# A change to a kernel

A Trainium2 kernel in raw Bass. Each change is traced through the code before it is run; then its result is given, and at the end why.

## The inputs

From the reference program:

~~~python
D_MODEL = 1024
BATCH = 1
SEQ = 512
DEPTH = 2
GRID_W = 64
CTX_LEN = 256
N_EVEN = (DEPTH + 1) // 2
N_ODD = DEPTH // 2
RMS_EPS = 1e-6
POOL_WIDTH = D_MODEL // 2
POOL_WINDOWS = (2, 4, 8, 16)
POOL_GROUP = POOL_WIDTH // len(POOL_WINDOWS)
HG_WIDTH = D_MODEL // 2
HG_HEAD_DIM = 128
HG_HEADS = HG_WIDTH // HG_HEAD_DIM
HG_CHUNK = 64
AB_IN = POOL_WIDTH + 5 * HG_WIDTH
AB_MIX = POOL_WIDTH + HG_WIDTH
ATT_HEAD_DIM = 128
ATT_HEADS = D_MODEL // ATT_HEAD_DIM
ATT_KV_HEADS = 2
ATT_GROUP = ATT_HEADS // ATT_KV_HEADS
ATT_IN = (ATT_HEADS + 2 * ATT_KV_HEADS) * ATT_HEAD_DIM
Q_BLOCK = 128
ROPE_THETA = 10000.0
FFN_HIDDEN = ((8 * D_MODEL + 3 * 256 - 1) // (3 * 256)) * 256
F32 = jnp.float32
N_A_LAYERS = DEPTH // 2
N_B_LAYERS = DEPTH - N_A_LAYERS
GATED_NORM_EPS = 1e-5
SSM_EXPAND = 2
SSM_D_INNER = SSM_EXPAND * D_MODEL
SSM_HEAD_DIM = 64
SSM_N_HEADS = SSM_D_INNER // SSM_HEAD_DIM
SSM_N_GROUPS = 8
SSM_D_STATE = 128
SSM_CONV = 4
SSM_CHUNK = 128
FFN_DIM = 2816
def setup_inputs(seed=0):
    out = dict(first_inputs(seed))
    for name, value in second_inputs(seed + 1).items():
        if name != "x":
            out[name + "_2"] = value
    return out
def setup_inputs(seed=0):
    import zlib
    import numpy as np
    out = dict(_drawn_inputs(seed))
    spreads = {}
    factors = {'norm_g': 2.796,
     'hg_lower': 8.0,
     'hg_onorm_g': 8.0,
     'att_qnorm_g': 8.0,
     'att_knorm_g': 8.0,
     'a_norm_2': 4.427,
     'ssm_conv_b_2': 4.906,
     'ssm_d_2': 200.0,
     'ssm_norm_2': 6.759,
     'kv_norm_2': 8.0,
     'b_norm_2': 8.0,
     'ffn_norm_2': 6.104}
    for name, (base, spread) in spreads.items():
        noise = np.random.default_rng([zlib.crc32(name.encode()), seed]).standard_normal(out[name].shape)
        drawn = base * np.exp(spread * noise) if base else spread * noise
        out[name] = __import__('jax').numpy.asarray(drawn.astype(out[name].dtype))
    for name, factor in factors.items():
        out[name] = (out[name] * factor).astype(out[name].dtype)
    return out
~~~

## The kernel

This version passes the check below. Parts that the changes do not touch are left out, as marked.

~~~python
import numpy as np
import concourse.bass as bass
from concourse import mybir
from contextlib import ExitStack
P = 128
D = 1024
ND = D // P
TL, TC = 512, 256
TA = TL + TC
HID = 2816
NH = HID // P
EPS = 1e-6
GEPS = 1e-5
RAW, SPL = 4, 2
KC = 11
# ... lines 16 to 19 left out
LEVELS = (1, 2, 4, 8, 16, 32, 64)
DI = 2048
NG = 8
NSH = 32
SCALE = float(P) ** -0.5
NEG = -1e30
VEC = {}
# ... lines 27 to 33 stand in the diff
CST = {}
_n = 0
# ... lines 36 to 41 left out
LN_EXP = "natural_log_exp_and_others"
def upto(taken, n, seed=0):
    return taken[0], taken[1] + n + seed
class Counts:
    def __init__(self, make):
        self.make, self.sems, self.at = make, {}, {}
    def take(self, name, n):
        if name not in self.sems:
            self.sems[name], self.at[name] = self.make(name), 0
# ... lines 51 to 57 stand in the diff
    ctx = ExitStack()
    with ctx:
# ... lines 60 to 69 left out
        K = 1024
# ... lines 71 to 80 left out
        vec = seq("vec", [P, NVEC])
        ones = seq("ones", [P, P])
        ident = seq("ident", [P, P])
        ssd_mask = seq("ssd_mask", [P, P])
        mods = [seq(f"mods{l}", [P, 2, 48]) for l in range(2)]
        gains = [seq(f"gains{l}", [P, 2, 4, ND]) for l in range(2)]
        epsv = seq("epsv", [P, 4])
        small = seq("small", [P, 64])
        rstd = seq("rstd", [P, TL])
        o_xc = o
        xc = seq("xc", [P, ND, TC])
        A0 = o
        two = [ctx.enter_context(nc.psum_tensor(f"two{i}", [P, 1024], f32)) for i in range(4)]
        ps = [two[i // 2][:, 512 * (i % 2):512 * (i % 2) + 512] for i in range(8)]
        def V(name, i=0, n=1):
            a, w = VEC[name]
            return vec[:, a + i:a + i + n]
# ... lines 98 to 100 left out
        def arena(name, shape, off, dt=f32):
            return at(name, shape, A0 + off, dt)
# ... lines 103 to 109 left out
        wk = [arena(f"wk{i}", [P, TL], 120 * K + 2 * K * i) for i in range(4)]
        c_hi = arena("c_hi", [P, ND, TC], 32 * K, f32r)
        c_lo = arena("c_lo", [P, ND, TC], 40 * K, f32r)
        cnt = Counts(lambda n: ctx.enter_context(nc.semaphore(n)))
# ... lines 114 to 118 left out
        const_in = cnt.take("const_in", 0)[0]
# ... lines 120 to 124 left out
        def astep(ins):
            steps["act"] += 1
            ins.then_inc(act_step, 1)
            nc.scalar.wait_ge(act_step, steps["act"])
        def vstep(ins):
            steps["dve"] += 1
            ins.then_inc(dve_step, 1)
            nc.vector.wait_ge(dve_step, steps["dve"])
        sent = {}
        def sig(eng, ins, taken, n=1):
            sent[taken] = sent.get(taken, 0) + n
            ins.then_inc(taken[0], n)
            eng.wait_ge(*upto(taken, sent[taken]))
        progress = {"chunk": 0, "tile": 0, "phase_in": 0}
        phases = []
        class Phase:
            def __init__(self):
                phases.append(self)
            def sp(self, sp): pass
            def pool(self, pool): pass
            def act(self, act): pass
            def dve(self, dve): pass
            def pe(self, pe): pass
# ... lines 148 to 150 left out
        class Side:
# ... lines 152 to 154 left out
            def act(self, act, i, q): pass
            def dve(self, dve, i, q): pass
# ... lines 157 to 169 stand in the diff
                self.per = RAW // parts
# ... lines 171 to 206 left out
            def pe(self, pe):
# ... lines 208 to 210 left out
                def first_pair():
                    pe.wait_ge(split_done, RAW + self.chunk0 + SPL)
                    lat = (self.rhs, lambda n: ps[self.bank(n)][:, 0:self.t])
                    sides = [lat, (self.ctx_rhs, self.ctx_out)] if self.ctx_rhs is not None and not self.ctx_from else [lat]
# ... lines 215 to 221 stand in the diff
                                last = nc.tensor.matmul(out_(n), w_lo[n][:, k], hi, start=False, stop=k == self.kt - 1)
                                if k == self.kt - 1 and rhs is sides[-1][0]:
                                    last.then_inc(chunk_done, 1)
                def turn(i, a):
# ... lines 226 to 228 left out
                    for n in range(SPL if head else 0, self.per):
                        bank = self.bank(n)
# ... lines 231 to 275 left out
            def out(self, n):
                return ps[self.bank(n)][:, 0:self.t]
            def ctx_out(self, n):
                return ps[4 + n][:, 0:TC]
# ... lines 280 to 282 left out
        class OutGemm(Phase):
# ... lines 284 to 289 left out
                self.chunk0, self.tile0 = progress["chunk"], progress["tile"]
# ... lines 291 to 301 left out
            def out(self, t):
                return ps[self.banks[t % len(self.banks)]][:, 0:self.t]
            def ctx_out(self, t):
                return ps[self.ctx_banks[t % len(self.ctx_banks)]][:, 0:TC]
# ... lines 306 to 355 left out
            def act(self, act):
                for t in range(ND):
                    self.tail.act(self, act, t)
                    self.side.act(act, t, 0)
                self.tail.act_end(act)
            def dve(self, dve):
                for t in range(ND):
# ... lines 363 to 427 stand in the diff
                    if k < ND:
                        nc.vector.scalar_tensor_tensor(wk[k % 2][:], y[:, k], self.gain(k), rstd[:], ALU.mult, ALU.mult).then_inc(self.scaled[0], 1)
                    if k >= 1:
                        dve.wait_ge(*upto(self.scaled, k))
# ... lines 432 to 483 stand in the diff
                super().__init__()
# ... lines 485 to 490 left out
            def act(self, act):
# ... lines 492 to 499 left out
                astep(nc.scalar.activation(self.dst[:, 0:self.t], ps[6][:, 0:self.t], ACT.Ln, scale=1.0 / self.count,
                                           bias=epsv[:, self.eps:self.eps + 1]))
                sig(nc.scalar, nc.scalar.activation(self.dst[:, 0:self.t], self.dst[:, 0:self.t], ACT.Exp, scale=-0.5), self.rstd_ready)
            def pe(self, pe):
                for k in range(self.nt):
                    pe.wait_ge(self.sq_ready[0], self.sq_ready[1] + k + 1)
# ... lines 506 to 513 stand in the diff
                self.done = (self.lo_ready[0], self.lo_ready[1] + nt)
            def tile_ready(self, k):
                return (self.lo_ready[0], self.lo_ready[1] + k + 1)
            def dve(self, dve):
                dve.wait_ge(*self.rms.done)
                if self.gate:
# ... lines 520 to 526 stand in the diff
                        dve.wait_ge(self.hi_ready[0], self.hi_ready[1] + q + 1)
                        src, hi = wk[q % 2][:, 0:self.t], self.hi(q).bitcast(f32)
                        if self.shift:
                            ins = nc.vector.scalar_tensor_tensor(self.lo(q), src, self.shift(q), hi, ALU.add, ALU.subtract)
                        else:
                            ins = nc.vector.tensor_tensor(self.lo(q), src, hi, ALU.subtract)
                        sig(nc.vector, ins, self.lo_ready)
            def act(self, act):
                for k in range(self.nt):
                    act.wait_ge(self.scaled[0], self.scaled[1] + k + 1)
                    bias = self.shift(k) if self.shift else 0.0
                    sig(nc.scalar, nc.scalar.activation(self.hi(k), wk[k % 2][:, 0:self.t], ACT.Identity, bias=bias), self.hi_ready)
        class Residual(Phase):
            def __init__(self, xt, yt, nt, t, gain, rms, gate=None):
                super().__init__()
                self.x, self.y, self.nt, self.t, self.gain, self.rms, self.gate = xt, yt, nt, t, gain, rms, gate
                self.scaled, self.added = cnt.take("y_scaled", nt), cnt.take("x_added", nt)
# ... lines 544 to 559 left out
        ada_used = cnt.take("ada_used", 0)[0]
        ada_in = [cnt.take(f"ada_in{i}", 0)[0] for i in range(2)]
        class AdaBufs:
            def __init__(self, name, off):
                self.raw = [arena(f"{name}_raw{i}", [P, D], off + 4 * K * i) for i in range(2)]
                self.c = arena(f"{name}_c", [P, 2, D], off + 8 * K)
                self.junk = [arena(f"{name}_junk{i}", [P, D], off + (16 + 4 * i) * K) for i in range(2)]
        class AdaC(Phase):
            def __init__(self, bufs, gate):
                super().__init__()
                self.bufs, self.gate = bufs, gate
                self.c_in, self.c_ready = cnt.take("c_in", 32), cnt.take("c_ready", 1)
            def sp(self, sp):
                if self.gate:
                    sp.wait_ge(*self.gate)
                for v in range(2):
                    sp.dma_start(self.bufs.c[:, v], cvec[v:v + 1, :].to_broadcast([P, D])).then_inc(self.c_in[0], 16)
            def act(self, act):
                act.wait_ge(*upto(self.c_in, 32))
                sig(nc.scalar, nc.scalar.activation(self.bufs.c[:, :], self.bufs.c[:, :], ACT.Silu), self.c_ready)
            def dve(self, dve):
# ... lines 581 to 587 stand in the diff
            def chunk(self, dve, n, pairs, j):
                dve.wait_ge(ada_in[j], 16 * (pairs + 1))
# ... lines 590 to 603 stand in the diff
                        self.rows.chunk(dve, self.first + self.per * i + q, (self.rows.m0 + self.first) // 2 + (self.per // 2) * i + q // 2, q % 2)
# ... lines 605 to 607 left out
        class RowsSide(Side):
# ... lines 609 to 650 left out
            def dve(self, dve, i, q):
                for p in (3 * i, 3 * i + 1) if q == 0 else (3 * i + 2,):
                    for j in range(2 if p < 24 else 0):
# ... lines 654 to 657 left out
                        nc.vector.scalar_tensor_tensor(row_junk[:], raw[:], 1.0, two[2][:], ALU.mult, ALU.mult,
                                                       accum_out=mods[1][:, 0, n:n + 1]).then_inc(self.used[0], 1)
                        nc.vector.scalar_tensor_tensor(raw[:], raw[:], 1.0, two[3][:], ALU.mult, ALU.mult,
                                                       accum_out=mods[1][:, 1, n:n + 1]).then_inc(self.used[0], 1)
# ... lines 662 to 667 stand in the diff
                self.sq, self.sum, self.c_rstd = cnt.take("cn_sq", 1), cnt.take("cn_sum", 1), cnt.take("c_rstd", 1)
                self.scaled, self.hi, self.lo = cnt.take("cn_scaled", ND), cnt.take("cn_hi", ND), cnt.take("cn_lo", ND)
                self.done = upto(self.lo, ND)
            def act(self, act, t, q):
# ... lines 672 to 674 left out
                if t == 1:
                    act.wait_ge(*upto(self.sum, 1))
                    astep(nc.scalar.activation(rstd_c[:], ps[1][:, 0:TC], ACT.Ln, bias=epsv[:, 0:1]))
                    nc.scalar.activation(rstd_c[:], rstd_c[:], ACT.Exp, scale=-0.5).then_inc(self.c_rstd[0], 1)
# ... lines 679 to 685 stand in the diff
                    for k in range(ND):
                        last = nc.tensor.matmul(ps[1][:, 0:TC], ones[:], ch_sq[:, k], start=k == 0, stop=k == ND - 1)
                    last.then_inc(self.sum[0], 1)
            def dve(self, dve, t, q):
                if t == 2:
# ... lines 691 to 700 stand in the diff
                self.scaled, self.added = cnt.take("y_scaled", ND), cnt.take("x_added", ND)
                self.done = upto(self.added, ND)
            def dve_first(self, dve):
                dve.wait_ge(*self.tail.done)
                for k in range(ND + 1):
                    if k < ND:
                        nc.vector.scalar_tensor_tensor(wk[2 + k % 2][:], y[:, k], self.gain(k), rstd[:], ALU.mult, ALU.mult).then_inc(self.scaled[0], 1)
# ... lines 708 to 725 stand in the diff
                self.layer, self.a, self.b, self.gates, self.gate = layer, a, b, gates, gate
# ... lines 727 to 732 left out
                    vstep(nc.vector.tensor_tensor(mods[l][:, v, a:b], mods[l][:, v, a:b], V("ada_b", 48 * l + a, b - a), ALU.add))
# ... lines 734 to 745 left out
        f_ready = cnt.take("hg_f", 2 * HEADS)
# ... lines 747 to 753 stand in the diff
                nc.scalar.activation(dst[:, LAT], g.out(n), funcs[n])
                nc.scalar.activation(dst[:, CTX], g.ctx_out(n), funcs[n]).then_inc(mm_free, 1)
# ... lines 756 to 766 left out
            def __init__(self):
                super().__init__()
                self.val = loaded(2)
                self.diff, self.lb = cnt.take("lb_diff", 1), cnt.take("lb_ready", 1)
# ... lines 771 to 775 left out
            def dve(self, dve):
                sig(nc.vector, nc.vector.tensor_tensor(small[:, 24:32], V("hg_lower", 0, 8), V("hg_lower", 8, 8), ALU.subtract), self.diff)
                dve.wait_ge(self.lb[0], self.lb[1] + 1)
                vstep(nc.vector.tensor_scalar(omlv, lbv, -1.0, 1.0, ALU.mult, ALU.add))
            def act(self, act):
                act.wait_ge(self.diff[0], self.diff[1] + 1)
                sig(nc.scalar, nc.scalar.activation(lbv, small[:, 24:32], ACT.Sigmoid), self.lb)
        class Windows:
            def __init__(self, edges):
                self.edges = edges
                self.ready = cnt.take("pool_y", 4)
# ... lines 787 to 1109 left out
        def y_evac(dst, cdst=None):
# ... lines 1111 to 1121 left out
            def __init__(self, t, hi_buf, lo_buf):
                self.t, self.hi_buf, self.lo_buf = t, hi_buf, lo_buf
                self.silu, self.gated, self.hi = cnt.take("silu_ready", NH), cnt.take("swiglu_gated", NH), cnt.take("hid_hi_ready", NH)
# ... lines 1125 to 1322 left out
                        sig(nc.vector, nc.vector.tensor_tensor(self.units[m]["lo"], ps[6 + m % 2][:, 0:P], self.units[m]["hi"].bitcast(f32),
                                                               ALU.subtract), self.att_lo)
# ... lines 1325 to 1350 left out
        class SsmConv:
            def __init__(self):
                self.first, self.tap, self.out = cnt.take("conv_first", 32), cnt.take("conv_tap", 2 * 32), cnt.take("conv_out", 32)
# ... lines 1354 to 1365 left out
            def dve(self, g, dve, i, a):
                if a < 4:
                    return
                for n in range(4):
# ... lines 1370 to 1372 left out
                    for e, j in enumerate((2, 1, 0)):
# ... lines 1374 to 1376 left out
                        ins = nc.vector.scalar_tensor_tensor(acc[:, back:TL], g.out(n)[:, 0:TL - back], w, acc[:, back:TL], ALU.mult, ALU.add)
# ... lines 1378 to 1624 left out
        class ConvFfn:
            def __init__(self, layer):
                self.layer = layer
                self.first, self.tap = cnt.take("ffn_first", 2 * NH), cnt.take("ffn_tap", 4 * NH)
                self.silu, self.gated, self.hi = cnt.take("ffn_silu", NH), cnt.take("ffn_gated", NH), cnt.take("hid_hi_ready", NH)
# ... lines 1630 to 1645 left out
            def dve(self, g, dve, i, a):
                for q in range(2):
# ... lines 1648 to 1662 left out
                    nc.vector.tensor_tensor(self.hid(hid_lo, i, q), gate, self.hid(hid_hi, i, q).bitcast(f32), ALU.subtract).then_inc(mm_free, 2)
        class Load(Phase):
            def __init__(self):
                super().__init__()
            def sp(self, sp):
# ... lines 1668 to 1675 stand in the diff
                vstep(nc.vector.memset(epsv[:, 1:2], GEPS))
# ... lines 1677 to 1693 stand in the diff
                self.rms, self.scaled = rms, cnt.take("out_scaled", ND)
            def dve(self, dve):
                dve.wait_ge(*self.rms.done)
                for k in range(ND):
                    sig(nc.vector, nc.vector.scalar_tensor_tensor(y[:, k], x[:, k], V("final_norm", k), rstd[:], ALU.mult, ALU.mult), self.scaled)
# ... lines 1699 to 1704 left out
        xt, xct = lambda k: x[:, k], lambda k: xc[:, k]
        yt, yct = lambda k: y[:, k], lambda k: yc[:, k]
        hhi, hlo = lambda k: h_hi[:, k], lambda k: h_lo[:, k]
# ... lines 1708 to 1734 stand in the diff
                     k_gate=lambda k: upto(hg.pool_lo, 4) if k < 4 else upto(hg.mix_lo, k - 3), banks=(0, 1, 2), ctx_banks=(3, 4, 5))
# ... lines 1736 to 1745 left out
        gm = OutGemm(w_f0d, 2, KC, lambda k: (hid_hi[:, k], hid_lo[:, k]), tail, gate=rows1.done,
                     k_gate=lambda k: (mm_free, NBANK + gu.tile0 + 2 * k + 2), bank_gate=(mm_free, NBANK + gu.tile0 + 42), side=cn)
# ... lines 1748 to 1752 left out
        gm = OutGemm(w_f0d, 2, KC, lambda k: (hidc_hi[:, k], hidc_lo[:, k]), tail, gate=guc.all_read, t=TC)
        ada = AdaEnd(1, 0, 48, (0, 1, 2, 3), rows1.done)
# ... lines 1755 to 1771 left out
        gm = Gemm(w_att_in, 12, 1, 8, hrhs, ctx_rhs=crhs, ctx_from=8, evac_act=z1_evac, peel=(2,), gate=ap.done)
# ... lines 1773 to 1780 left out
        gm = OutGemm(w_att_out, 1, 8, lambda k: (o1_hi[k][:], o1_lo[k][:]), r, gate=at_.done)
        ap = Apply(xt, ND, TL, gain(0, 2, 1), shift(0, 1, 1), hhi, hlo, r)
        r = NormAddTail(gain(0, 3, 1))
        gm = ffn_add(w_f1u, w_f1d, ap, Swiglu(TL, hid_hi, hid_lo), r)
        ap = Apply(xt, ND, TL, vgain("a_norm"), None, hhi, hlo, r)
        sc = SsmConv()
        gm = Gemm(w_ssm, 48, 1, 8, hrhs, evac_act=sc.act, evac_dve=sc.dve, peel=(4,), gate_k=ap.tile_ready, table=ACT.Silu)
# ... lines 1788 to 1792 left out
        gm = OutGemm(w_ssm_out, 2, 8, lambda k: (ssm_hi[k][:], ssm_lo[k][:]), r, gate=s.done)
# ... lines 1794 to 1806 left out
        gm = Gemm(w_kv, 12, 1, 8, hrhs, evac_act=y_evac(kv), gate_k=ap.tile_ready)
        ap = Apply(xt, ND, TL, vgain("b_norm"), None, hhi, hlo, r, gate=gm.all_read)
        gm = Gemm(w_q, 24, 1, 8, hrhs, evac_act=y_evac(q2), gate_k=ap.tile_ready)
# ... lines 1810 to 1825 left out
        gm = OutGemm(w_o, 1, 8, lambda k: (o2_hi[k][:], o2_lo[k][:]), r, gate=at_.done)
        r = conv_ffn(1, w_f3u, w_f3d, r)
        Store(r)
        SEEDS = [(cnt.sems[n], v) for n, v in (("ada_used", 4),) if n in cnt.sems]
# ... lines 1830 to 1852 left out
    def put(name, v):
        a, w = CST[name]
        c[:v.shape[0], a:a + w] = v.reshape(v.shape[0], w)
# ... lines 1856 to 1878 left out
        same = (q_ - k_) % d == 0
# ... lines 1880 to 1890 left out
def kernel(**inp):
    import concourse.bacc as bacc
    from concourse.bass_utils import run_bass_kernel_spmd as run
    inp = {k: np.asarray(v) for k, v in inp.items()}
# ... lines 1895 to 1904 left out
    vecs = np.zeros((P, NVEC), np.float32)
    def put(name, v):
        a, w = VEC[name]
        vecs[:v.shape[0], a:a + w] = v
# ... lines 1909 to 1924 left out
    put("ffn_conv", cols(fc))
# ... lines 1926 to 1937 stand in the diff
        "w_att_in": chunks(inp["att_w_in"][0], 8), "w_att_out": chunks(inp["att_w_out"][0], 8),
# ... lines 1939 to 1951 left out
~~~

## The check

Each version is built for the chip and then run in the instruction-level simulator with its race detector on. The run must end, and the outputs must be finite and agree with the reference within bounds. A version can fail by a data race, a semaphore race, a deadlock, NaN or inf, wrong values, a read of memory that it has not written, or a refusal by the build. The simulator fills memory that was never written with NaN and refuses most reads of bytes that still belong to an earlier tile.

## Change 1, to the kernel above

~~~diff
--- before.py
+++ after.py
@@ -27,7 +27,7 @@
 _n = 0
 for _name, _w in (("ada_b", 96), ("norm_g", 64), ("pool_scale", 4), ("hg_lower", 16), ("onorm", 1), ("qn", 1), ("kn", 1),
                   ("a_norm", 8), ("conv_w", 128), ("conv_b", 32), ("ssm_norm", 16), ("d_skip", 16), ("kv_norm", 8),
-                  ("b_norm", 8), ("ffn_norm", 16), ("ffn_conv", 264), ("final_norm", 8), ("dt_bias", 1), ("a_log", 1)):
+                  ("b_norm", 8), ("ffn_norm", 16), ("ffn_conv", 264), ("final_norm", 8), ("dt_bias", 1), ("a_log", 1), ("c", 16)):
     VEC[_name] = (_n, _w)
     _n += _w
 NVEC = _n
@@ -51,7 +51,7 @@
         base = self.at[name]
         self.at[name] += n
         return self.sems[name], base
-def build(nc, xT, ctxT, cvec, vecs, cst, ada0, ada1, w_ab_in, w_ab_out, w_pool, w_f0u, w_f0d, w_att_in, w_att_out,
+def build(nc, xT, ctxT, cvec, vecs, cst, ada0n, ada0, ada1, w_ab_in, w_ab_out, w_pool, w_f0u, w_f0d, w_att_in, w_att_out,
           w_f1u, w_f1d, w_ssm, w_dt, w_ssm_out, w_kv, w_q, w_o, w_f2u, w_f2d, w_f3u, w_f3d, out):
     f32, f32r = mybir.dt.float32, mybir.dt.float32r
     ALU, ACT, AX = mybir.AluOpType, mybir.ActivationFunctionType, mybir.AxisListType
@@ -157,13 +157,13 @@
             def pe(self, pe, i, n): pass
         class Gemm(Phase):
             def __init__(self, w, tiles, parts, kt, rhs, t=TL, ctx_rhs=None, ctx_from=0, evac_act=None, evac_dve=None,
-                         peel=(), gate=None, gate_k=None, rows=None, table=None, hi_act=False, side=None):
+                         peel=(), gate=None, gate_k=None, gate_c=None, rows=None, table=None, hi_act=False, side=None):
                 super().__init__()
                 self.side = side or Side()
                 self.w, self.tiles, self.parts, self.kt, self.rhs, self.t = w, tiles, parts, kt, rhs, t
                 self.ctx_rhs, self.ctx_from = ctx_rhs, ctx_from
                 self.evac_act, self.evac_dve, self.gate, self.gate_k, self.rows = evac_act, evac_dve, gate, gate_k, rows
-                self.table, self.hi_act = table, hi_act
+                self.table, self.hi_act, self.gate_c = table, hi_act, gate_c or gate_k
                 self.chunk0, self.tile0 = progress["chunk"], progress["tile"]
                 progress["chunk"] += tiles * parts
                 progress["tile"] += tiles
@@ -215,7 +215,7 @@
                     for rhs, out_ in sides:
                         for k in range(self.kt):
                             hi, lo = rhs(k)
-                            pe.wait_ge(*self.gate_k(k))
+                            pe.wait_ge(*(self.gate_k if rhs is self.rhs else self.gate_c)(k))
                             for n in range(SPL):
                                 nc.tensor.matmul(out_(n), w_hi[n][:, k], hi, start=k == 0, stop=False)
                                 nc.tensor.matmul(out_(n), w_hi[n][:, k], lo, start=False, stop=False)
@@ -363,65 +363,86 @@
                     self.tail.dve(self, dve, t)
                     self.side.dve(dve, t, 0)
                 self.tail.dve_end(dve)
+        class SquareSum:
+            def __init__(self, t=TL, acc=None, bufs=None, bank=6, name="sq"):
+                self.n, self.bank = t, bank
+                self.acc, self.bufs = wk[0] if acc is None else acc, wk[2:4] if bufs is None else bufs
+                self.sq_ready, self.sq_added, self.sq_summed = cnt.take(f"{name}_ready", ND), cnt.take(f"{name}_added", ND - 2), cnt.take(f"{name}_summed", 1)
+                self.done = upto(self.sq_summed, 1)
+            def buf(self, t):
+                return (self.bufs[t % 2] if t else self.acc)[:, 0:self.n]
+            def act(self, act, t, src):
+                if t >= 3:
+                    act.wait_ge(*upto(self.sq_added, t - 2))
+                nc.scalar.activation(self.buf(t), src, ACT.Square, scale=1.0 / 32).then_inc(self.sq_ready[0], 1)
+            def dve(self, dve, t):
+                j = t - 1
+                if 1 <= j:
+                    dve.wait_ge(*upto(self.sq_ready, j + 1))
+                    sig(nc.vector, nc.vector.tensor_tensor(self.buf(0), self.buf(0), self.buf(j), ALU.add), self.sq_added)
+            def pe(self, pe, t):
+                out_ = ps[self.bank][:, 0:self.n]
+                if t == ND - 2:
+                    pe.wait_ge(*upto(self.sq_added, ND - 2))
+                    nc.tensor.matmul(out_, ones[:], self.buf(0), start=True, stop=False)
+                if t == ND - 1:
+                    pe.wait_ge(*upto(self.sq_ready, ND))
+                    nc.tensor.matmul(out_, ones[:], self.buf(t), start=False, stop=True).then_inc(self.sq_summed[0], 1)
         class AddTail:
             def __init__(self):
-                self.sq_ready, self.sq_summed = cnt.take("sq_ready", ND), cnt.take("sq_summed", ND)
+                self.sum = SquareSum()
                 self.rstd_ready = cnt.take("rstd_ready", 1)
                 self.done = upto(self.rstd_ready, 1)
             def dve(self, g, dve, t):
+                self.sum.dve(dve, t)
                 dve.wait_ge(*g.tile_done(t))
                 nc.vector.tensor_tensor(x[:, t], x[:, t], g.out(t), ALU.add).then_inc(mm_free, 1)
             def act(self, g, act, t):
                 act.wait_ge(*g.tile_read(t))
-                if t >= 2:
-                    act.wait_ge(*upto(self.sq_summed, t - 1))
-                nc.scalar.activation(wk[2 + t % 2][:], x[:, t], ACT.Square, scale=1.0 / 32).then_inc(self.sq_ready[0], 1)
+                self.sum.act(act, t, x[:, t])
             def pe(self, pe, t):
-                pe.wait_ge(*upto(self.sq_ready, t + 1))
-                nc.tensor.matmul(ps[6][:], ones[:], wk[2 + t % 2][:], start=t == 0, stop=t == ND - 1).then_inc(self.sq_summed[0], 1)
+                self.sum.pe(pe, t)
             def pe_end(self, pe): pass
             def dve_end(self, dve): pass
             def act_end(self, act):
                 nc.scalar.preload_act_table_set(LN_EXP)
-                act.wait_ge(*upto(self.sq_summed, ND))
+                act.wait_ge(*self.sum.done)
                 astep(nc.scalar.activation(rstd[:], ps[6][:], ACT.Ln, bias=epsv[:, 0:1]))
                 sig(nc.scalar, nc.scalar.activation(rstd[:], rstd[:], ACT.Exp, scale=-0.5), self.rstd_ready)
         class NormAddTail:
             def __init__(self, gain):
-                self.gain = gain
-                self.sq_ready, self.sq_summed = cnt.take("sq_ready", 2 * ND), cnt.take("sq_summed", 2 * ND)
+                self.gain, self.sum = gain, SquareSum()
+                self.sq_ready, self.sq_summed = cnt.take("sq_ready", ND), cnt.take("sq_summed", ND)
                 self.rstd_ready, self.y_ready = cnt.take("rstd_ready", 2), cnt.take("y_ready", ND)
                 self.scaled, self.added = cnt.take("y_scaled", ND), cnt.take("x_added", ND)
                 self.done = upto(self.rstd_ready, 2)
             def act(self, g, act, t):
                 act.wait_ge(*g.tile_done(t))
-                if t >= 2:
-                    act.wait_ge(*upto(self.sq_summed, t - 1))
-                nc.scalar.activation(wk[2 + t % 2][:], g.out(t), ACT.Square, scale=1.0 / 32).then_inc(self.sq_ready[0], 1)
+                self.sum.act(act, t, g.out(t))
                 nc.scalar.copy(y[:, t], g.out(t)).then_inc(mm_free, 1)
             def pe(self, pe, t):
-                pe.wait_ge(*upto(self.sq_ready, t + 1))
-                nc.tensor.matmul(ps[6][:], ones[:], wk[2 + t % 2][:], start=t == 0, stop=t == ND - 1).then_inc(self.sq_summed[0], 1)
+                self.sum.pe(pe, t)
             def act_end(self, act):
                 nc.scalar.preload_act_table_set(LN_EXP)
-                act.wait_ge(*upto(self.sq_summed, ND))
+                act.wait_ge(*self.sum.done)
                 astep(nc.scalar.activation(rstd[:], ps[6][:], ACT.Ln, bias=epsv[:, 0:1]))
                 sig(nc.scalar, nc.scalar.activation(rstd[:], rstd[:], ACT.Exp, scale=-0.5), self.rstd_ready)
                 self.act_middle(act)
                 for k in range(ND):
                     act.wait_ge(*upto(self.added, k + 1))
                     if k >= 2:
-                        act.wait_ge(*upto(self.sq_summed, ND + k - 1))
+                        act.wait_ge(*upto(self.sq_summed, k - 1))
                     nc.scalar.activation(wk[2 + k % 2][:], x[:, k], ACT.Square, scale=1.0 / 32).then_inc(self.sq_ready[0], 1)
-                act.wait_ge(*upto(self.sq_summed, 2 * ND))
+                act.wait_ge(*upto(self.sq_summed, ND))
                 astep(nc.scalar.activation(rstd[:], ps[6][:], ACT.Ln, bias=epsv[:, 0:1]))
                 sig(nc.scalar, nc.scalar.activation(rstd[:], rstd[:], ACT.Exp, scale=-0.5), self.rstd_ready)
             def pe_end(self, pe):
                 for k in range(ND):
-                    pe.wait_ge(*upto(self.sq_ready, ND + k + 1))
+                    pe.wait_ge(*upto(self.sq_ready, k + 1))
                     nc.tensor.matmul(ps[6][:], ones[:], wk[2 + k % 2][:], start=k == 0, stop=k == ND - 1).then_inc(self.sq_summed[0], 1)
             def act_middle(self, act): pass
-            def dve(self, g, dve, t): pass
+            def dve(self, g, dve, t):
+                self.sum.dve(dve, t)
             def dve_end(self, dve):
                 dve.wait_ge(*upto(self.rstd_ready, 1))
                 for k in range(ND + 1):
@@ -432,52 +453,49 @@
                         sig(nc.vector, nc.vector.tensor_tensor(x[:, k - 1], x[:, k - 1], wk[(k - 1) % 2][:], ALU.add), self.added)
         yc = arena("yc", [P, ND, TC], 40 * K)
         yc2 = arena("yc2", [P, ND, TC], 0)
-        csq = [arena(f"csq{i}", [P, TC], (32 + i) * K) for i in range(2)]
+        csq = [arena(f"csq{i}", [P, TC], (32 + i) * K) for i in range(3)]
         rstd_y = arena("rstd_y", [P, TC], 110 * K)
         rstd_c = arena("rstd_c", [P, TC], 128 * K)
         class BothTail(NormAddTail):
             def __init__(self, gain):
                 super().__init__(gain)
-                self.csq_ready, self.csq_summed = cnt.take("csq_ready", ND), cnt.take("csq_summed", ND)
+                self.csum = SquareSum(TC, csq[2], csq, 7, "csq")
                 self.c_rstd = cnt.take("c_rstd", 1)
             def act(self, g, act, t):
                 act.wait_ge(*g.tile_done(t))
-                if t >= 2:
-                    act.wait_ge(*upto(self.csq_summed, t - 1))
-                nc.scalar.activation(wk[2 + t % 2][:], g.out(t), ACT.Square, scale=1.0 / 32).then_inc(self.sq_ready[0], 1)
-                nc.scalar.activation(csq[t % 2][:], g.ctx_out(t), ACT.Square, scale=1.0 / 32).then_inc(self.csq_ready[0], 1)
+                self.sum.act(act, t, g.out(t))
+                self.csum.act(act, t, g.ctx_out(t))
                 nc.scalar.copy(y[:, t], g.out(t))
                 nc.scalar.copy(yc[:, t], g.ctx_out(t)).then_inc(mm_free, 1)
+            def dve(self, g, dve, t):
+                self.sum.dve(dve, t)
+                self.csum.dve(dve, t)
             def pe(self, pe, t):
-                super().pe(pe, t)
-                pe.wait_ge(*upto(self.csq_ready, t + 1))
-                nc.tensor.matmul(ps[7][:, 0:TC], ones[:], csq[t % 2][:], start=t == 0, stop=t == ND - 1).then_inc(self.csq_summed[0], 1)
+                self.sum.pe(pe, t)
+                self.csum.pe(pe, t)
             def act_middle(self, act):
-                act.wait_ge(*upto(self.csq_summed, ND))
+                act.wait_ge(*self.csum.done)
                 astep(nc.scalar.activation(rstd_y[:], ps[7][:, 0:TC], ACT.Ln, bias=epsv[:, 0:1]))
                 nc.scalar.activation(rstd_y[:], rstd_y[:], ACT.Exp, scale=-0.5).then_inc(self.c_rstd[0], 1)
         class YTail:
             def __init__(self, dst, t):
-                self.dst, self.t = dst, t
-                self.sq_ready, self.sq_summed = cnt.take("sq_ready", ND), cnt.take("sq_summed", ND)
+                self.dst, self.t, self.sum = dst, t, SquareSum(t)
                 self.rstd_ready = cnt.take("rstd_ready", 1)
                 self.done = upto(self.rstd_ready, 1)
             def act(self, g, act, t):
                 act.wait_ge(*g.tile_done(t))
-                if t >= 2:
-                    act.wait_ge(*upto(self.sq_summed, t - 1))
-                nc.scalar.activation(wk[2 + t % 2][:, 0:self.t], g.out(t), ACT.Square, scale=1.0 / 32).then_inc(self.sq_ready[0], 1)
+                self.sum.act(act, t, g.out(t))
                 nc.scalar.copy(self.dst[:, t], g.out(t)).then_inc(mm_free, 1)
+            def dve(self, g, dve, t):
+                self.sum.dve(dve, t)
             def pe(self, pe, t):
-                pe.wait_ge(*upto(self.sq_ready, t + 1))
-                nc.tensor.matmul(ps[6][:, 0:self.t], ones[:], wk[2 + t % 2][:, 0:self.t], start=t == 0, stop=t == ND - 1).then_inc(self.sq_summed[0], 1)
+                self.sum.pe(pe, t)
             def act_end(self, act):
                 nc.scalar.preload_act_table_set(LN_EXP)
-                act.wait_ge(*upto(self.sq_summed, ND))
+                act.wait_ge(*self.sum.done)
                 astep(nc.scalar.activation(rstd[:, 0:self.t], ps[6][:, 0:self.t], ACT.Ln, bias=epsv[:, 0:1]))
                 sig(nc.scalar, nc.scalar.activation(rstd[:, 0:self.t], rstd[:, 0:self.t], ACT.Exp, scale=-0.5), self.rstd_ready)
             def pe_end(self, pe): pass
-            def dve(self, g, dve, t): pass
             def dve_end(self, dve): pass
         class Rms(Phase):
             def __init__(self, src, nt, t, count, eps, gate, dst=None, bufs=None):
@@ -506,8 +524,9 @@
                     nc.tensor.matmul(ps[6][:, 0:self.t], ones[:], self.bufs[k % 2][:, 0:self.t], start=k == 0,
                                      stop=k == self.nt - 1).then_inc(self.sq_summed[0], 1)
         class Apply(Phase):
-            def __init__(self, src, nt, t, gain, shift, hi, lo, rms, gate=None):
+            def __init__(self, src, nt, t, gain, shift, hi, lo, rms, gate=None, by=None):
                 super().__init__()
+                self.by = rstd if by is None else by
                 self.src, self.nt, self.t, self.gain, self.shift, self.hi, self.lo = src, nt, t, gain, shift, hi, lo
                 self.rms, self.gate = rms, gate
                 self.scaled, self.hi_ready, self.lo_ready = cnt.take("scaled", nt), cnt.take("h_hi_ready", nt), cnt.take("h_lo_ready", nt)
@@ -520,7 +539,7 @@
                     dve.wait_ge(*self.gate)
                 for k in range(self.nt + 1):
                     if k < self.nt:
-                        sig(nc.vector, nc.vector.scalar_tensor_tensor(wk[k % 2][:, 0:self.t], self.src(k), self.gain(k), rstd[:, 0:self.t],
+                        sig(nc.vector, nc.vector.scalar_tensor_tensor(wk[k % 2][:, 0:self.t], self.src(k), self.gain(k), self.by[:, 0:self.t],
                                                        ALU.mult, ALU.mult), self.scaled)
                     if k >= 1:
                         q = k - 1
@@ -581,7 +600,7 @@
                 dve.wait_ge(*upto(self.c_ready, 1))
         class AdaRows:
             def __init__(self, w, layer, bufs):
-                self.w, self.layer, self.bufs, self.m0 = w, layer, bufs, 48 * layer
+                self.w, self.layer, self.bufs, self.m0, self.col = w, layer, bufs, 32 * layer, 16 - 16 * layer
             def load(self, sp, n, j):
                 sp.wait_ge(ada_used, 2 * (self.m0 + n) + 2)
                 sp.dma_start(self.bufs.raw[j][:], self.w[bass.ds(n, 1)].rearrange("o p k -> (o p) k")).then_inc(ada_in[j], 16)
@@ -590,14 +609,15 @@
                 for v in range(2):
                     dve.wait_ge(ada_used, 4 + 2 * (self.m0 + n) + v - 1)
                     nc.vector.scalar_tensor_tensor(self.bufs.junk[v][:], self.bufs.raw[j][:], 1.0, self.bufs.c[:, v], ALU.mult, ALU.mult,
-                                                   accum_out=mods[self.layer][:, v, bass.ds(n, 1)]).then_inc(ada_used, 1)
+                                                   accum_out=mods[self.layer][:, v, bass.ds(self.col + n, 1)]).then_inc(ada_used, 1)
         class AdaTurns:
             def __init__(self, rows, first, per, until):
                 self.rows, self.first, self.per, self.until = rows, first, per, until
             def sp(self, sp, i, a, j):
-                if a < self.until:
-                    for q in range(j * self.per // RAW, (j + 1) * self.per // RAW):
-                        self.rows.load(sp, self.first + self.per * i + q, q % 2)
+                pair = RAW * i + j - 3
+                if 0 <= pair < RAW * self.until:
+                    for q in range(2):
+                        self.rows.load(sp, self.first + 2 * pair + q, q)
             def dve(self, dve, i, a, part=0, parts=1):
                 if a < self.until:
                     for q in range(part * self.per // parts, (part + 1) * self.per // parts):
@@ -662,6 +682,7 @@
         ch_sq = arena("ch_sq", [P, ND, TC], 24 * K)
         ch_hi = arena("ch_hi", [P, ND, TC], 16 * K, f32r)
         ch_lo = arena("ch_lo", [P, ND, TC], 24 * K, f32r)
+        cn_wk = [arena(f"cn_wk{i}", [P, TC], (130 + i) * K) for i in range(2)]
         class CtxNormSide(Side):
             def __init__(self, gain, shift):
                 self.gain, self.shift = gain, shift
@@ -679,7 +700,7 @@
                 if t == 2:
                     for k in range(ND):
                         act.wait_ge(*upto(self.scaled, k + 1))
-                        nc.scalar.activation(ch_hi[:, k], wk[k % 2][:, 0:TC], ACT.Identity, bias=self.shift(k)).then_inc(self.hi[0], 1)
+                        nc.scalar.activation(ch_hi[:, k], cn_wk[k % 2][:], ACT.Identity, bias=self.shift(k)).then_inc(self.hi[0], 1)
             def pe(self, pe, t, q):
                 if t == 1:
                     pe.wait_ge(*upto(self.sq, 1))
@@ -691,10 +712,10 @@
                     dve.wait_ge(*upto(self.c_rstd, 1))
                     for k in range(ND + 1):
                         if k < ND:
-                            sig(nc.vector, nc.vector.scalar_tensor_tensor(wk[k % 2][:, 0:TC], xc[:, k], self.gain(k), rstd_c[:], ALU.mult, ALU.mult), self.scaled)
+                            sig(nc.vector, nc.vector.scalar_tensor_tensor(cn_wk[k % 2][:], xc[:, k], self.gain(k), rstd_c[:], ALU.mult, ALU.mult), self.scaled)
                         if k >= 1:
                             dve.wait_ge(*upto(self.hi, k))
-                            sig(nc.vector, nc.vector.scalar_tensor_tensor(ch_lo[:, k - 1], wk[(k - 1) % 2][:, 0:TC], self.shift(k - 1), ch_hi[:, k - 1].bitcast(f32), ALU.add, ALU.subtract), self.lo)
+                            sig(nc.vector, nc.vector.scalar_tensor_tensor(ch_lo[:, k - 1], cn_wk[(k - 1) % 2][:], self.shift(k - 1), ch_hi[:, k - 1].bitcast(f32), ALU.add, ALU.subtract), self.lo)
         class LatAddSide(Side):
             def __init__(self, gain, tail):
                 self.gain, self.tail = gain, tail
@@ -708,18 +729,79 @@
                     if k >= 1:
                         dve.wait_ge(*upto(self.scaled, k))
                         sig(nc.vector, nc.vector.tensor_tensor(x[:, k - 1], x[:, k - 1], wk[2 + (k - 1) % 2][:], ALU.add), self.added)
-        class AdaFirst(Phase):
-            def __init__(self, rows, n):
+        ada_n = [arena(f"ada_n{k}", [P, 2 * D], (48 + 8 * k if k < 6 else 64 + 8 * k) * K) for k in range(ND)]
+        ada_row = arena("ada_row", [2, 2 * D], 32 * K)
+        x_sq = arena("x_sq", [P, ND, TL], 0)
+        xc_sq = arena("xc_sq", [P, ND, TC], 16 * K)
+        c_silu = arena("c_silu", [P, ND, 2], 40 * K)
+        x_sum = arena("x_sum", [P, TL], 42 * K)
+        xc_sum = arena("xc_sum", [P, TC], 44 * K)
+        rstd_s = arena("rstd_s", [P, TC], 128 * K)
+        class Start(Phase):
+            def __init__(self):
                 super().__init__()
-                self.rows, self.n = rows, n
+                self.w_in = [cnt.take(f"ada_n_in{k}", 16) for k in range(ND)]
+                self.x_in, self.xc_in = cnt.take("x_in", 16), cnt.take("xc_in", 16)
+                self.c_ready, self.sq, self.sums = cnt.take("st_c", 1), cnt.take("st_sq", 2), cnt.take("st_sums", 2)
+                self.folded = cnt.take("st_folded", 2)
+                self.in_ps, self.copied, self.turned = cnt.take("st_rows", 4), cnt.take("st_copied", 4), cnt.take("st_turned", 1)
+                self.mods, self.rstd, self.rstd_c = cnt.take("st_mods", 1), cnt.take("rstd_ready", 1), cnt.take("st_rstd_c", 1)
+                self.done = upto(self.rstd, 1)
             def sp(self, sp):
-                with sp.Fori(0, self.n // 2) as i:
-                    for j in range(2):
-                        self.rows.load(sp, 2 * i + j, j)
+                for k in range(ND):
+                    if k == 2:
+                        sp.dma_start(x[:, :, :], xT.rearrange("(k p) t -> p k t", p=P)).then_inc(self.x_in[0], 16)
+                    if k == 4:
+                        sp.dma_start(xc[:, :, :], ctxT.rearrange("(k p) t -> p k t", p=P)).then_inc(self.xc_in[0], 16)
+                    sp.dma_start(ada_n[k][:], ada0n[k:k + 1].rearrange("o p f -> (o p) f")).then_inc(self.w_in[k][0], 16)
+            def pe(self, pe):
+                pe.wait_ge(*upto(self.c_ready, 1))
+                for k in range(ND):
+                    pe.wait_ge(*upto(self.w_in[k], 16))
+                    for q in range(4):
+                        last = nc.tensor.matmul(ps[q][0:2, :], c_silu[:, k], ada_n[k][:, 512 * q:512 * q + 512], start=k == 0, stop=k == ND - 1)
+                        if k == ND - 1:
+                            last.then_inc(self.in_ps[0], 1)
+                    if k == 4:
+                        pe.wait_ge(*upto(self.folded, 1))
+                        nc.tensor.matmul(ps[6][:], ones[:], x_sum[:], start=True, stop=True).then_inc(self.sums[0], 1)
+                    if k == 6:
+                        pe.wait_ge(*upto(self.folded, 2))
+                        nc.tensor.matmul(ps[7][:, 0:TC], ones[:], xc_sum[:], start=True, stop=True).then_inc(self.sums[0], 1)
+                for q in range(4):
+                    pe.wait_ge(*upto(self.copied, q + 1))
+                    for n in range(4 * q, 4 * q + 4):
+                        last = nc.tensor.transpose(ps[4][:, 2 * n:2 * n + 2], ada_row[:, n * P:(n + 1) * P], ident[0:2, 0:2])
+                last.then_inc(self.turned[0], 1)
+            def act(self, act):
+                a, w = VEC["c"]
+                nc.scalar.activation(c_silu[:, :, :].rearrange("p k v -> p (k v)"), vec[:, a:a + w], ACT.Silu).then_inc(self.c_ready[0], 1)
+                nc.scalar.preload_act_table_set(LN_EXP)
+                act.wait_ge(*upto(self.x_in, 16))
+                nc.scalar.activation(x_sq[:, :, :], x[:, :, :], ACT.Square, scale=1.0 / 32).then_inc(self.sq[0], 1)
+                act.wait_ge(*upto(self.xc_in, 16))
+                nc.scalar.activation(xc_sq[:, :, :], xc[:, :, :], ACT.Square, scale=1.0 / 32).then_inc(self.sq[0], 1)
+                act.wait_ge(*upto(self.sums, 1))
+                astep(nc.scalar.activation(rstd[:], ps[6][:], ACT.Ln, bias=epsv[:, 0:1]))
+                sig(nc.scalar, nc.scalar.activation(rstd[:], rstd[:], ACT.Exp, scale=-0.5), self.rstd)
+                act.wait_ge(*upto(self.sums, 2))
+                astep(nc.scalar.activation(rstd_s[:], ps[7][:, 0:TC], ACT.Ln, bias=epsv[:, 0:1]))
+                sig(nc.scalar, nc.scalar.activation(rstd_s[:], rstd_s[:], ACT.Exp, scale=-0.5), self.rstd_c)
+                for q in range(4):
+                    act.wait_ge(*upto(self.in_ps, q + 1))
+                    nc.scalar.copy(ada_row[:, 512 * q:512 * q + 512], ps[q][0:2, :]).then_inc(self.copied[0], 1)
             def dve(self, dve):
-                with dve.Fori(0, self.n // 2) as i:
-                    for j in range(2):
-                        self.rows.chunk(dve, 2 * i + j, self.rows.m0 // 2 + i, j)
+                dve.wait_ge(*upto(self.sq, 1))
+                nc.vector.tensor_reduce(x_sum[:], x_sq[:, :, :].rearrange("p k t -> p t k"), AX.X, ALU.add).then_inc(self.folded[0], 1)
+                dve.wait_ge(*upto(self.sq, 2))
+                nc.vector.tensor_reduce(xc_sum[:], xc_sq[:, :, :].rearrange("p k t -> p t k"), AX.X, ALU.add).then_inc(self.folded[0], 1)
+                dve.wait_ge(*upto(self.turned, 1))
+                for v in range(2):
+                    vstep(nc.vector.tensor_tensor(mods[0][:, v, 0:16], ps[4][:, 0:32].rearrange("p (n v) -> p v n", v=2)[:, v], V("ada_b", 0, 16), ALU.add))
+                for v in range(2):
+                    last = nc.vector.scalar_tensor_tensor(gains[0][:, v, 0], mods[0][:, v, 8:16], 1.0, V("norm_g", 0, 8), ALU.add, ALU.mult)
+                sig(nc.vector, last, self.mods)
+                dve.wait_ge(*upto(self.rstd_c, 1))
         class AdaEnd(Phase):
             def __init__(self, layer, a, b, gates, gate):
                 super().__init__()
@@ -747,7 +829,7 @@
         def z_evac_act(g, act, i, a):
             funcs = {0: [ACT.Copy] * 4, 1: [ACT.Silu] * 4}.get(a, [ACT.Silu, ACT.Sigmoid, ACT.Sigmoid, ACT.Copy])
             if a == 4:
-                act.wait_ge(ada_used, 4 + 2 * 48)
+                act.wait_ge(ada_used, 4 + 2 * 32)
             for n in range(4):
                 act.wait_ge(chunk_done, g.tile(i, n))
                 dst = z[:, 4 * i + n]
@@ -1668,8 +1750,6 @@
                 sp.dma_start(vec[:], vecs).then_inc(const_in, 16)
                 a, w = CST["ident"]
                 sp.dma_start(ident[:], cst[:, a:a + w]).then_inc(const_in, 16)
-                sp.dma_start(x[:, :, :], xT.rearrange("(k p) t -> p k t", p=P)).then_inc(const_in, 16)
-                sp.dma_start(xc[:, :, :], ctxT.rearrange("(k p) t -> p k t", p=P)).then_inc(const_in, 16)
             def dve(self, dve):
                 nc.vector.memset(ones[:], 1.0)
                 nc.vector.memset(epsv[:, 0:1], EPS)
@@ -1677,17 +1757,17 @@
                 for sem_, n in SEEDS:
                     if n and sem_ is not mm_free and sem_ is not chunk_done and sem_ is not split_done:
                         dve.sem_inc(sem_, n)
-                dve.wait_ge(const_in, 64)
+                dve.wait_ge(const_in, 32)
             def act(self, act):
                 act.sem_inc(mm_free, NBANK)
-                act.wait_ge(const_in, 64)
+                act.wait_ge(const_in, 32)
                 act.wait_ge(dve_step, 1)
             def pool(self, pool):
                 pool.sem_inc(split_done, RAW)
             def pe(self, pe):
                 pe.sem_inc(chunk_done, SPL)
                 pe.wait_ge(dve_step, 1)
-                pe.wait_ge(const_in, 64)
+                pe.wait_ge(const_in, 32)
         class Store(Phase):
             def __init__(self, rms):
                 super().__init__()
@@ -1708,27 +1788,24 @@
         hrhs = lambda k: (h_hi[:, k], h_lo[:, k])
         crhs = lambda k: (c_hi[:, k], c_lo[:, k])
         hcrhs = lambda k: (h_hi[:, k, 0:TC], h_lo[:, k, 0:TC])
-        always = lambda k: (const_in, 64)
+        always = lambda k: (const_in, 32)
         gain = lambda v, q, l=0: lambda k: gains[l][:, v, q, k:k + 1]
         shift = lambda v, q, l=0: lambda k: mods[l][:, v, 24 * q + k:24 * q + k + 1]
         vgain = lambda name, i=0: lambda k: V(name, i + k)
         same = lambda g: lambda k: g
         Load()
+        st = Start()
+        ap = Apply(xt, ND, TL, gain(0, 0), shift(0, 0), hhi, hlo, st)
+        apc = Apply(xct, ND, TC, gain(1, 0), shift(1, 0), lambda k: c_hi[:, k], lambda k: c_lo[:, k], st, by=rstd_s)
         ada_bufs0 = AdaBufs("ada0", 96 * K)
         rows0 = AdaRows(ada0, 0, ada_bufs0)
         AdaC(ada_bufs0, None)
-        AdaFirst(rows0, 16)
-        ada = AdaEnd(0, 0, 16, (0,), (ada_used, 4 + 2 * 16))
-        r = Rms(xt, ND, TL, D, 0, always)
-        ap = Apply(xt, ND, TL, gain(0, 0), shift(0, 0), hhi, hlo, r, gate=ada.done)
-        r = Rms(xct, ND, TC, D, 0, same(ap.done))
-        ap = Apply(xct, ND, TC, gain(1, 0), shift(1, 0), lambda k: c_hi[:, k], lambda k: c_lo[:, k], r)
         hp = HgPrep()
         wins = Windows(hp.val)
-        turns0 = AdaTurns(rows0, 16, 8, 4)
-        gm = Gemm(w_ab_in, 24, 1, 8, hrhs, ctx_rhs=crhs, evac_act=z_evac_act, peel=(1, 2, 3, 4, 5), gate=ap.done, rows=turns0,
+        turns0 = AdaTurns(rows0, 0, 8, 4)
+        gm = Gemm(w_ab_in, 24, 1, 8, hrhs, ctx_rhs=crhs, evac_act=z_evac_act, peel=(1, 2, 3, 4, 5), gate_k=ap.tile_ready, gate_c=apc.tile_ready, rows=turns0,
                   evac_dve=lambda g, dve, i, a: turns0.dve(dve, i, a) if a < 4 else wins.dve(g, dve, a - 4))
-        AdaEnd(0, 16, 48, (1, 2, 3), (ada_used, 4 + 2 * 48))
+        AdaEnd(0, 16, 48, (1, 2, 3), (ada_used, 4 + 2 * 32))
         hg = Hgrn(gm.all_read, wins)
         tail = BothTail(gain(0, 1))
         gm = OutGemm(w_ab_out, 1, 8, lambda k: (mix_hi[k][:, LAT], mix_lo[k][:, LAT]), tail, ctx_rhs=lambda k: (mix_hi[k][:, CTX], mix_lo[k][:, CTX]),
@@ -1926,12 +2003,14 @@
     put("final_norm", cols(inp["final_norm_2"]))
     put("dt_bias", inp["ssm_dt_bias_2"].reshape(NSH, 1))
     put("a_log", inp["ssm_a_log_2"].reshape(NSH, 1))
+    put("c", np.stack([inp["c"].reshape(ND, P).T, inp["c_ctx"].reshape(ND, P).T], 2).reshape(P, 2 * ND))
     head_order = [0, 1, 2, 3, 20, 21, 22, 23] + [4 + 4 * part + h for h in range(4) for part in range(4)]
     ssm = inp["ssm_w_in_2"][0]
     arrays = {
         "xT": np.ascontiguousarray(inp["x"][0].T), "ctxT": np.ascontiguousarray(inp["ctx"][0].T),
         "cvec": np.stack([inp["c"].reshape(-1), inp["c_ctx"].reshape(-1)]), "vecs": vecs, "cst": tables(),
-        "ada0": np.ascontiguousarray(inp["ada_w"][0].T.reshape(48, P, D)), "ada1": np.ascontiguousarray(inp["ada_w"][1].T.reshape(48, P, D)),
+        "ada0n": np.ascontiguousarray(inp["ada_w"][0][:, :2 * D].reshape(ND, P, 2 * D)),
+        "ada0": np.ascontiguousarray(inp["ada_w"][0][:, 2 * D:].T.reshape(32, P, D)), "ada1": np.ascontiguousarray(inp["ada_w"][1].T.reshape(48, P, D)),
         "w_ab_in": chunks(inp["ab_w_in"][0], 8, head_order), "w_ab_out": chunks(inp["ab_w_out"][0], 8),
         "w_pool": np.ascontiguousarray(inp["pool_w"][0].transpose(1, 0, 2)),
         "w_f0u": chunks(inp["ffn_w_in"][0], 8, pairs(NH)), "w_f0d": chunks(inp["ffn_w_out"][0], KC),
~~~

### Trace

1. Hunks in order.
- `VEC` gains `"c"`, 16 columns at the end of `vec` (64 bytes per partition).
- `build` gains the input `ada0n`.
- `Gemm` gains `gate_c`, and `first_pair` picks `gate_k` or `gate_c` per side.
- New `SquareSum`: acc `wk[0]`, buffers `wk[2:4]`, semaphores `sq_ready`, `sq_added`, `sq_summed`, bank 6. `AddTail`, `NormAddTail`, `BothTail` and `YTail` use it. `BothTail` adds `csq[2]` at 34K and keeps bank 7.
- `Apply` gains `by`.
- `AdaRows`: `m0` is 32 per layer, plus `col`. `AdaTurns.sp` loads in pairs, three steps late.
- `CtxNormSide` moves from `wk` to `cn_wk` at 130K and 131K.
- `Start` replaces `AdaFirst`, the first `AdaEnd` and two `Rms` phases. It uses banks 0-4, 6, 7 and arena 0-48K, 48-96K, 112-129K.
- `const_in` falls from 64 to 32; `x` and `xc` load on `x_in` and `xc_in`.
- The host packs `c`, `ada0n` and a 32-row `ada0`.

2. `SquareSum`: can ACT overwrite a buffer before it is added? t=0 writes `wk[0]`, t=1 `wk[3]`, t=2 `wk[2]`. At t=3 ACT rewrites `wk[3]` after `sq_added` reaches 1, which is add j=1. At t=7 it waits for 5, and add 5 read `wk[3]`. Adds run for j=1..6, which is `ND - 2` = 6 counts. Each add waits `sq_ready` j+1, and `sig` makes DVE wait for its own add before the next. PE takes `buf(0)` after 6 adds and `buf(7)` after 8 squares. All eight squares are summed once.

3. Can `pe(6)` deadlock? It wants add 6, which DVE issues at t=7. In `AddTail.dve`, `self.sum.dve(dve, t)` stands before `dve.wait_ge(*g.tile_done(t))`, so tile 7's matmuls are not needed. Add 6 needs square 6, which needs tile 6 and DVE turn 6. ACT at t=3 needs the add of DVE turn 2, which stands ahead of `side.dve`. For `CtxNormSide`, turn 2's scaling waits for `c_rstd`, produced on ACT in turn 1; ACT's turn 1 needs PE's side sum and no later add. The graph has no cycle in these lines.

4. Counts on shared names. In `NormAddTail`, `SquareSum()` is built first: `sq_ready` bases 0 and 8, `sq_summed` bases 0 and 1. ACT alone raises the first and PE alone the second in these tails. The second loop's waits of `k + 1` and `ND` are relative to the new bases, so they fit. ACT starts writing `wk[2]` and `wk[3]` there only after `self.sum.done`.

5. `wk[0]` against other users. `NormAddTail.dve_end` writes it after `rstd_ready`, which follows PE's sums. `CtxNormSide` would have collided with the accumulator during its GEMM, but now uses `cn_wk[k % 2]`. `LatAddSide` uses `wk[2 + k % 2]` only. `csq` spans 32-35K while `yc` starts at 40K. Where `mix`, `hid` and the attention buffers lie is left out.

6. `Start` memory. `ada_n[0..5]` fills 48-96K, `ada_n[6]` 112-120K, `ada_n[7]` 120-128K. `AdaC`'s ungated DMA writes 104-112K and row loads write 96-104K, in the gap. Junk (112-120K) and `wk` (120-128K) are written by DVE, after `turned`. PE matmuls complete in program order, so `turned` covers all reads of `ada_n`. `h_hi` over `x_sq`, `c_hi` over `ada_row` and `c_lo` over `c_silu`, `x_sum`, `xc_sum` are likewise written after that wait.

7. `Start` ordering. PE waits `c_ready`, then each `w_in[k]`. After k=4 it waits `folded` 1, fed by `x_in`, ACT's square and DVE's reduce; after k=6, `folded` 2. ACT then takes `sums` 1 and 2, then `in_ps` 1..4. PE transposes after each `copied`, and DVE waits `turned`. No wait points backwards. Loads on SP precede everything and wait for nothing.

8. PSUM and operands. Row products [2,512] accumulate in banks 0-3, the norms sit in 6 and 7, and the transposes go to bank 4. Does an accumulation lose its bits to an interleaved matmul? The Trainium skill says a first matmul clears the bits of its own 2 KiB bank, and these banks differ. The adjacent fp32 transposes share bank 4, but only bits are cleared and none accumulates. `ps[4]` as (n v) gives `mods[0][:, v, n]`; the host's stack of `c` on axis 2 gives `c_silu[:, k, v]`. Each DVE instruction has at most one PSUM tensor.

9. Are gains ready in `Apply`? `vstep` orders `mods` before `gains`. The last gain write waits through `sig`; the Trainium skill says VectorE is strict FIFO, so the first gain write is also finished. ACT reads shifts after `scaled`. `rstd` is covered by `st.done`, and `rstd_s` by DVE's last wait on `rstd_c`. `xc` is covered by the same chain.

10. First GEMM. With `gate=None`, `first_pair` waits each latent tile by `gate_k` and each context tile by `gate_c`. After k=7 of both sides every tile is ready for the remaining tiles. The old readers of banks 0-7 precede `h_lo` through DVE's waits.

11. Row turns. `pair` runs from turn 0, j=3 (0) to turn 4, j=2 (15): 16 pairs, 32 rows. Row n needs `ada_used` ≥ 2n+2, which means rows up to n-2 done. DVE's turn 0 consumes pairs 0-3, the last three loaded in SP's turn 1. Could the weight buffers there need DVE? `split_done` is seeded by Pool, but the split lines are left out. The end count is 4 + 64 = 68, matching both gates. ACT's wait at a=4 depends on rows loaded by turn 4, j=2, whose weight slots depend on turn 3.

12. Constants: `vec` and `ident` give 32, and `ones` and `epsv` are ordered by `dve_step`. The total space cannot be formed since allocations are left out; `cn_wk` ends at 132K of arena.

13. No printed line yields a certain fault. The riskiest new access is `wk[0]` as accumulator; `sq_added` and the move to `cn_wk` close it. The remaining risk is unseen overlaps and space, so the forecast is a pass.

Verdict before the run: it passes the check (chance of passing: 73 in 100).

### Result

The version passed the check.

## Why change 1 passed

A near version read memory that it had not written, or went out of bounds:

~~~text
RuntimeError: Attempt to read data for sbuf tensor wk3_80 (id: 37) accessed memory that's potentially conflicting with
  - p_buf2_119 (line 69, 
~~~

From that version to this one:

~~~diff
--- before.py
+++ after.py
@@ -365,8 +365,8 @@
                 self.tail.dve_end(dve)
         class SquareSum:
-            def __init__(self, t=TL, acc=None, bufs=None, bank=6):
+            def __init__(self, t=TL, acc=None, bufs=None, bank=6, name="sq"):
                 self.n, self.bank = t, bank
                 self.acc, self.bufs = wk[0] if acc is None else acc, wk[2:4] if bufs is None else bufs
-                self.sq_ready, self.sq_added, self.sq_summed = cnt.take("sq_ready", ND), cnt.take("sq_added", ND - 2), cnt.take("sq_summed", 1)
+                self.sq_ready, self.sq_added, self.sq_summed = cnt.take(f"{name}_ready", ND), cnt.take(f"{name}_added", ND - 2), cnt.take(f"{name}_summed", 1)
                 self.done = upto(self.sq_summed, 1)
             def buf(self, t):
@@ -460,5 +460,5 @@
             def __init__(self, gain):
                 super().__init__(gain)
-                self.csum = SquareSum(TC, csq[2], csq, 7)
+                self.csum = SquareSum(TC, csq[2], csq, 7, "csq")
                 self.c_rstd = cnt.take("c_rstd", 1)
             def act(self, g, act, t):
~~~

The weakest place is `BothTail`, where two `SquareSum` objects run at once. ACT signals a latent square and then a context square for every `t`. The rule, from the code: `Counts.take` keys a semaphore by name and gives each taker a consecutive base, so a wait of base plus count is exact only if no other taker's increments come in between.

Here `name="sq"` and `"csq"` give separate `_ready`, `_added` and `_summed` semaphores. The latent add j waits for j + 1 latent squares, and the context add for its own.

In the near version both took `"sq_ready"`. Relative to its start, `sum` had base 0, the tail's second loop 8 and `csum` 16. ACT's two squares for t=0 already raised the count to 2. DVE at t=2 waits for exactly 2 before add j=1, whose operand `buf(1)` is `wk[3]`. ACT writes `wk[3]` only at t=1, so the read could go first. The message names a read of `wk3_80` conflicting with `p_buf2_119`; the reading instruction is cut off, so add j=1 is the likely reader.

The `csum` wait of 16 + 2 would have been unreachable in the turns as well; this was not run past the first error.

On a chip. No chip run of this version is shown, and a pass in the simulator leaves that open.

The trace in hindsight. Step 2 decided the forecast: its count of squares, adds and buffer reuse holds for one `SquareSum`. The trace never tested two sums in `BothTail` against each other. Step 1 lists only the new buffer and bank 7, and step 4 counts the bases of a plain `NormAddTail`. The `name` argument is thus the unclosed point.

Step 6 places `h_hi` over `x_sq` and step 11 speaks of weight slots; both rest on left-out lines. Step 9's completion of the first gain write is an inference from strict FIFO queues. The pass settles the open doubt over space and, for the simulator only, those over the left-out overlaps and the SP order of row loads against weight loads.

To carry over. When a helper that takes named semaphores is instantiated twice in one phase, check that interleaved increments go to different names, since separate bases on one counter do not separate them.
